# A change to a kernel

A Trainium2 kernel in raw Bass. Each change is traced through the code before it is run; then its result is given, and at the end why.

## The inputs

From the reference program:

~~~python
D_MODEL = 1024
BATCH = 1
SEQ = 512
DEPTH = 1
HEAD_DIM = 64
N_SB = 4
N_MOBA = 4
N_FOX = 4
N_DSA = 4
BRANCH_W = 4 * HEAD_DIM
N_BRANCH = 4
Q_BLOCK = 128
MOBA_BLOCK = 256
MOBA_TOPK = 3
MOBA_Q_CHUNK = 32
DSA_TOPK = 256
IDX_HEADS = 8
IDX_DIM = 32
T5_BUCKETS = 32
T5_MAX_DIST = 128
D_FF = 2816
CONV_W = 3
RMS_EPS = 1e-6
NEG_BIG = -1e30
IN_SIZES = (
    [BRANCH_W] * 3
    + [BRANCH_W] * 3
    + [BRANCH_W] * 3 + [N_FOX]
    + [BRANCH_W, HEAD_DIM, HEAD_DIM]
    + [IDX_HEADS * IDX_DIM, IDX_DIM, IDX_HEADS]
)
P_IN = int(sum(IN_SIZES))
IN_SPLITS = tuple(int(v) for v in np.cumsum(IN_SIZES)[:-1])
DEPTH_2 = 2
MIX_WIDTH = D_MODEL
N_GROUPS = 4
GROUP_WIDTH = MIX_WIDTH // N_GROUPS
EPS = 1e-6
ROPE_THETA = 10000.0
MLA_HEADS = 4
MLA_NOPE = 64
MLA_ROPE = 32
MLA_V = GROUP_WIDTH // MLA_HEADS
MLA_Q_LORA = 256
MLA_KV_LORA = 128
ATTN_BLOCK = 128
SG_HEADS = 4
SG_CHUNK = 128
SG_HALF = GROUP_WIDTH
HG_HEADS = 4
HG_KEY = 128
HG_VAL = GROUP_WIDTH // HG_HEADS
RET_QK = 64
def setup_inputs(seed=0):
    out = dict(first_inputs(seed))
    for name, value in second_inputs(seed + 1).items():
        if name != "x":
            out[name + "_2"] = value
    return out
def setup_inputs(seed=0):
    import zlib
    import numpy as np
    out = dict(_drawn_inputs(seed))
    spreads = {}
    factors = {}
    for name, (base, spread) in spreads.items():
        noise = np.random.default_rng([zlib.crc32(name.encode()), seed]).standard_normal(out[name].shape)
        drawn = base * np.exp(spread * noise) if base else spread * noise
        out[name] = __import__('jax').numpy.asarray(drawn.astype(out[name].dtype))
    for name, factor in factors.items():
        out[name] = (out[name] * factor).astype(out[name].dtype)
    return out
~~~

## The kernel

This version passes the check below. Parts that the changes do not touch are left out, as marked.

~~~python
import itertools
from contextlib import ExitStack
import numpy as np
import concourse.bass as bass
from concourse import mybir
F32 = mybir.dt.float32
F32R = mybir.dt.float32r
U8 = mybir.dt.uint8
I32 = mybir.dt.int32
ACT = mybir.ActivationFunctionType
ALU = mybir.AluOpType
AX = mybir.AxisListType
P = 128
S = 512
TT = S // P
# ... lines 16 to 18 left out
FC = FF // P
HD = 64
NH = 4
# ... lines 22 to 36 left out
              fxf=2304, dsq=2308, dsk=2564, dsv=2628, ixq=2692, ixk=2948, ixw=2980)
B_COLS = dict(cq=0, ckv=256, zu=416, zv=672, hq=928, hf=1440, hi=1952, hg=2208,
# ... lines 39 to 45 stand in the diff
A_NROWS = 32 + 2 * FC
L_ROWS = dict(ffn1=0, mix=8, q=16, kv=18, sg=19, lb=21, hg=25, ret=27, ffn2=29, ple=37)
# ... lines 48 to 122 left out
    key = [np.exp((P - 1 - p).astype(f32) * g) for g in lg]
# ... lines 124 to 143 left out
    def up(self, *what):
        self.n += self.unit
        if what:
            self.same(*what)
        return self.sem, self.unit
    def same(self, *what):
        assert what not in self.book.marks, what
        self.book.marks[what] = (self.name, self.n)
class Engine(Count):
    def at(self, *what):
        known = self.book.known
        if known is None:
            return self.sem, 1
        name, n = known.marks[what]
        return self.book.sems[name], n
    def last(self):
        return self.sem, self.n
def program(nc, x, out, k, scratch, book):
# ... lines 162 to 185 left out
    sb("between", [P, 48])
# ... lines 187 to 191 left out
    def C(name, rows=slice(0, P)):
        a, n = CONST_AT[name]
        return const[rows, a:a + n]
    spot = [0]
    def area(n, at=None):
# ... lines 197 to 236 left out
    def operand(at, n=DC):
        return chunks(ar[:, at:at + n * S], n)
    yh, yl = operand(0), operand(4096)
    mh, ml = operand(9216), operand(13312)
# ... lines 241 to 267 left out
    zu, zv = chunks(area(1024)), area(1024).rearrange("p (i d) -> p i d", i=TT)
# ... lines 269 to 285 left out
    hn = chunks(area(1024))
    hT = chunks(area(1024))
    gnt = chunks(area(1024))
# ... lines 289 to 291 left out
    sgw = area(512, scratch_at + 2184 + 1024).rearrange("p (h s) -> p h s", h=NH)
    sgwT = area(512).rearrange("p (h s) -> p h s", h=NH)
    sgb = area(P)
    sgbb = chunks(area(256))
# ... lines 296 to 310 left out
    bank = [ctx.enter_context(nc.psum_tensor(f"bank{i}", [P, S], F32)) for i in range(8)]
    SC, PT, OB = bank[4:6], bank[6], bank[7]
# ... lines 313 to 317 left out
    T = Engine(book, book.sems["tensor_done"], "tensor_done")
    V = Engine(book, book.sems["vector_done"], "vector_done")
    A = Engine(book, book.sems["scalar_done"], "scalar_done")
    Q = Engine(book, book.sems["stores"], "stores")
# ... lines 322 to 327 left out
    Q.unit = 16
    pair_of = {}
    done_at = {}
    block = ctx.enter_context(nc.Block())
    ident = C("ident")
    @block.sync
    def _(sp):
        def load(dst, src, *what):
            sp.dma_start(dst, src).then_inc(*loads.up(*what))
        def rowload(dst, src, n):
            load(dst[0:n, :], src.rearrange("(c q) -> c q", q=P))
        def piece(*parts):
            s = load_at.n % 2
            for dst, src in parts:
                if load_at.n >= 2:
                    sp.wait_ge(split, 2 * load_at.n - 2)
                sp.dma_start(dst(raw[:, s, :]), src).then_inc(landed[s], 16)
# ... lines 345 to 358 left out
        def slab(w, c0):
            whole(w, c0)
            whole(w, c0 + P)
# ... lines 362 to 365 left out
        sp.dma_start(xraw, x.rearrange("(i p) d -> p i d", p=P)).then_inc(*first_loads.up())
        sp.dma_start(const[:, :], k["const"]).then_inc(*first_loads.up("x"))
# ... lines 368 to 401 left out
        def ffn(w_gate, w_up, w_down, between=None):
# ... lines 403 to 417 left out
        up = k["w_up"][0]
        ffn(up[:, 0:FF], up[:, FF:2 * FF], k["w_down"][0])
        for l in range(LAYERS):
# ... lines 421 to 425 left out
            def tables(n):
                if n == 2:
                    sp.wait_ge(*Q.at("added", "c", DC - 1))
                    load(pos_i.bitcast(I32), k["positions_2"].to_broadcast([P, S]), "pos")
                if n == 8:
                    sp.wait_ge(*Q.at("pos_in"))
# ... lines 432 to 439 left out
            whole(w, B_COLS["ckv"] + HD)
            slab(w, B_COLS["hi"])
            slab(w, B_COLS["hq"] + 256)
            for name in ("rq", "rv", "rk"):
                slab(w, B_COLS[name])
            two_rows(at_layer("mla_w_uq"), 0, 0, NH * MLA_D)
            ukv = at_layer("mla_w_ukv").rearrange("p (h c) -> p h c", h=NH)
            def keys_or_values(i):
# ... lines 448 to 459 stand in the diff
                if n == FC + 8:
                    sp.wait_ge(*Q.at("hidden", f"g{l}", FC - 1))
# ... lines 462 to 464 left out
            for j in range(4):
                slab(pg, j * 256)
# ... lines 467 to 469 left out
        for i in range(TT):
            sp.wait_ge(*Q.at("out_ready", i))
            sp.dma_start(rows[:, i, :], outrow[:, i, :]).then_inc(*Q.up("stored", i))
        sp.wait_ge(*Q.last())
# ... lines 474 to 487 left out
    def _(pe):
        slabs = {}
        turn = [0]
        def slab_start(key, wide=False, ring=2):
            s = (turn[0] + 1) % (3 if wide else ring)
            turn[0] = s
            if s in slabs:
                pe.wait_ge(*T.at("evac", *slabs[s]))
            slabs[s] = key
            pair_of[key] = s
            return s
# ... lines 499 to 518 left out
        def gemm_fm(key, rhs, ready=None, order=range(DC), wide=False):
# ... lines 520 to 541 left out
        def gemm_half(key, rhs, b, wide=False):
# ... lines 543 to 561 left out
        def both_slots_fm(key, rhs):
# ... lines 563 to 567 left out
            ins.then_inc(*T.up("gemm", *key))
# ... lines 569 to 580 left out
        now = [0]
        def grains_fm(key, rhs, ring=2):
# ... lines 583 to 599 left out
        def grains_tm(key, rhs, ring=2):
# ... lines 601 to 625 left out
                yield "end" if tiles[0] else None
# ... lines 627 to 639 left out
        def attention(tag, score, value, mode, between=None, begun=None, behind=None):
            def scores(u):
                hh, i = u // TT, u % TT
                if u >= 2:
                    pe.wait_ge(*T.at("score_used", tag, u - 2))
                score(SC[u % 2], hh, i).then_inc(*T.up("score", tag, u))
            scores(0)
            scores(1)
            if begun:
                begun()
            for u in range(NH * TT):
                hh, i = u // TT, u % TT
                pe.wait_ge(*T.at("prob", tag, u))
                if u >= 1:
                    pe.wait_ge(*T.at("probT", tag, u - 1))
                p = (prob if mode == 1 else lprob)[:, u % 2, :]
                pt = (probT if mode == 1 else lprobT)[:, u % 2, :]
                for j in range(i + 1):
                    ins = pe.transpose(PT[:, j * P:j * P + P], p[:, j * P:j * P + P], ident)
                ins.then_inc(*T.up("turned", tag, u))
                if u + 2 < NH * TT:
                    scores(u + 2)
                if between:
                    between(u)
                pe.wait_ge(*T.at("probT", tag, u))
                r = hh % 2 * HD
                for j in range(i + 1):
                    ins = pe.matmul(OB[r:r + HD, i * P:i * P + P], value(hh, j), pt[:, j * P:j * P + P],
                                    start=(j == 0), stop=(j == i))
                ins.then_inc(*T.up("pv", tag, u))
                if behind:
                    behind(u)
# ... lines 672 to 778 left out
        def branch(key, rhs2, wide=False):
# ... lines 780 to 819 left out
        def ffn(tag, rhs, after, far, between=lambda q, kk: None):
# ... lines 821 to 827 left out
            for q in range(4):
                s = slab_start((tag, "d", q), True)
                for kk in range(FC // 2):
# ... lines 831 to 843 left out
                    def second(b):
                        for i in range(2):
                            end = kk == FC // 2 - 1 and i == 1
# ... lines 847 to 873 left out
        for l in range(LAYERS):
# ... lines 875 to 888 left out
            def rotations(key, first, n, ready):
                s = slab_start(key)
                pe.wait_ge(*T.at("evac", *ready))
# ... lines 892 to 894 left out
                ins.then_inc(*T.up("gemm", *key))
                done_at[key] = now[0]
                yield "end"
            def latent_queries(j):
# ... lines 899 to 908 left out
                else:
                    ins.then_inc(*T.up("gemm", "uq", j, l))
# ... lines 911 to 913 left out
            def latent_keys():
# ... lines 915 to 918 left out
                ins.then_inc(*T.up("gemm", "uk", l))
                done_at["uk", l] = now[0]
                yield "end"
            def latent_values():
                s = slab_start(("uv", l))
                ins = token_major(s, kv_in, piece_cols(256, 512, 256))
                piece_used(ins, "gemm", "uv", l)
# ... lines 926 to 949 stand in the diff
                done_at["sgm", l] = now[0]
                yield "end"
            stream = itertools.chain(
                grains_tm(("hi", l), xk), rotations(("rot", 2, l), NH, 1, ("ckv", l)), grains_fm(("hq", 1, l), xk),
                grains_fm(("rq", l), xk), grains_tm(("rv", l), xk), grains_fm(("rk", l), xk),
# ... lines 955 to 961 stand in the diff
                while due[0] > 0 and stop[0] != now[0]:
                    due[0] -= 1
                    if next(stream, None) == "end":
                        stop[0] = now[0]
# ... lines 966 to 1000 left out
            def recurrence_out(hh):
                r = hh % 2 * HD
                where = {(1, 0): 0, (2, 1): 1, (3, 2): 2, (2, 0): 3, (3, 1): 4, (3, 0): 5}
                if hh == 0:
                    pe.wait_ge(*T.at("evac", "hi", l))
                    pe.wait_ge(*T.at("ms_read", f"kv{l}"))
                if hh == 2:
                    pe.wait_ge(*T.at("gin", "h", 0, l))
# ... lines 1009 to 1017 left out
                ins.then_inc(*T.up("hg_pv", hh, l))
            def mean_square(tag, c, psum, src):
                pe.wait_ge(*T.at("gsq", tag, c, l))
                pe.matmul(psum[:, :], C("group"), src, start=True, stop=True).then_inc(*T.up("gms", tag, c, l))
# ... lines 1022 to 1038 left out
            def recurrence_ends():
# ... lines 1040 to 1042 left out
                mean_square("h", 1, OB, gnt[:, 0, :])
            def ret_swaps(n0):
                for n in (n0, n0 + 1):
                    src = (rq, rk)[n // 2][:, n % 2, :]
                    if n >= 2:
                        pe.wait_ge(*T.at("ret_rot", n - 2, l))
                    pe.matmul(bank[2 + n % 2][:, :], C("swap"), src, start=True, stop=True)\
                        .then_inc(*T.up("ret_swap", n, l))
# ... lines 1051 to 1056 stand in the diff
                return slice(i * P, i * P + P)
            def ret_turn():
                for c in range(2):
                    pe.wait_ge(*T.at("ret_rot", 2 + c, l))
                    for j in range(TT - 1):
                        ins = pe.transpose(bank[2 + c][:, chunk(j)], rk[:, c, chunk(j)], ident)
                    ins.then_inc(*T.up("ret_turned", c, l))
            def ret_states():
                pe.wait_ge(*T.at("ret_keys", l))
                for hh in range(NH):
                    r = hh % 2 * HD
                    for j in range(TT - 1):
                        a = (hh // 2 * 3 + j) * HD
                        ins = pe.matmul(bank[2][r:r + HD, a:a + HD], gnr[hh // 2][:, j * P + r:j * P + r + HD],
# ... lines 1071 to 1076 stand in the diff
                    ins = pe.matmul(bank[3][:, chunk(i)], heads(rk, hh)[:, chunk(i)], heads(rq, hh)[:, chunk(i)],
                                    start=True, stop=True)
                ins.then_inc(*T.up("ret_score", hh, l))
# ... lines 1080 to 1086 stand in the diff
                for i in range(TT):
                    ins = pe.matmul(bank[2][r:r + HD, chunk(i)], rv[:, i, hh * HD:hh * HD + HD], rw[:, hh % 2, chunk(i)],
# ... lines 1089 to 1091 left out
                                        rqd[r:r + HD, hh // 2, chunk(i)], start=False, stop=True)
                ins.then_inc(*T.up("ret_pv", hh, l))
# ... lines 1094 to 1117 stand in the diff
                    ret_out(2)
                    ret_out(3)
# ... lines 1120 to 1132 stand in the diff
                if (q, kk) in ((2, 5), (3, 7)):
                    c = q - 2
# ... lines 1135 to 1137 left out
                    for i in range(TT):
                        ins = pe.transpose(OB[:, i * P:i * P + P], pin[:, i, c * P:c * P + P], ident)
# ... lines 1140 to 1165 left out
    def _(act):
        def copy_pair(key, dst, scale=1.0, f=ACT.Copy):
            s = evac_start(key)
            for b in range(2):
                ins = act.activation(dst[b], bank[2 * s + b][:, :], f, scale=scale)
                ins.then_inc(*A.up(*(("evac", *key) if b == 1 else ())))
        def evac_start(key):
            act.wait_ge(*A.at("gemm", *key))
            return pair_of[key]
        def copy_tm(key, dst, f=ACT.Copy):
            copy_pair(key, [dst[:, 2 * b:2 * b + 2, :].rearrange("p i d -> p (i d)") for b in range(2)], f=f)
        def first_parts(tag, src, dst, ready="xn"):
            for i, a in enumerate(src):
                if ready:
                    act.wait_ge(*A.at(*((ready, i) if ready == "mixed" else (ready, tag, i))))
                act.activation(dst[:, i, :], a, ACT.Copy).then_inc(*A.up("xh", tag, i))
        def normed_input(tag, after, c, gain, dst, first_gain=None):
            act.wait_ge(*A.at("added", after, c))
            act.activation(dst[:, c, :], h[:, c, :], ACT.Copy, scale=gain[:, c:c + 1]).then_inc(*A.up("xh", tag, c))
# ... lines 1185 to 1206 left out
        hk8 = [h[:, i, :] for i in range(DC)]
# ... lines 1208 to 1214 stand in the diff
                if u >= 2:
                    act.wait_ge(*A.at("turned", tag, u - 2))
# ... lines 1217 to 1222 stand in the diff
                n = (u % TT + 1) * P
                act.wait_ge(*A.at("turned", tag, u))
                act.activation(lprobT[:, u % 2, 0:n], PT[:, 0:n], ACT.Copy).then_inc(*A.up("probT", tag, u))
                if between:
                    between(u)
                if u % (2 * TT) == 2 * TT - 1:
                    c = u // (2 * TT)
                    act.wait_ge(*A.at("pv", tag, u))
                    act.activation(cq[:, c, :], OB[:, :], ACT.Copy).then_inc(*A.up("o", tag, c))
        def attentions(tags, between):
# ... lines 1233 to 1241 left out
            for v in range(len(tags) * m):
# ... lines 1243 to 1247 left out
                act.activation(probT[:, u % 2, 0:n], PT[:, 0:n], ACT.Copy).then_inc(*A.up("probT", tag, u))
# ... lines 1249 to 1251 left out
        def out_half(tag, u, b):
            c = u // (2 * TT)
            act.wait_ge(*A.at("pv", tag, u))
            if b and c == 0:
                act.wait_ge(*A.at("branch_split", b - 1))
                if b >= 2:
                    act.wait_ge(*A.at("evac", "branch", b - 2, DC // 2 - 1))
            act.activation(attn[:, c, :], OB[:, :], ACT.Copy).then_inc(*A.up("o", tag, c))
            act.wait_ge(*A.last())
            act.activation(op_hi[:, b % 2 * 2 + c, :], attn[:, c, :], ACT.Copy).then_inc(*A.up("branch_first", b, c))
        def gate_on(b, g, dst):
            s = evac_start(("gate", b, g))
            if b < 3 and 4 * b + g >= 2:
                act.wait_ge(*A.at("evac", "branch", *divmod(4 * b + g - 2, DC // 2)))
            for c in range(2):
                act.activation(dst[:, c, :], bank[2 * s + c][:, :], other_table(ACT.Sigmoid))\
                    .then_inc(*A.up(*(("evac", "gate", b, g) if c else ())))
        def decay_table(hh):
            s = evac_start(("fxt", hh))
            act.wait_ge(*A.at("score_used", "mb", 4 * hh + 3))
            act.activation(bias[:, hh, :], bank[2 * s][:, :], ACT.Copy).then_inc(*A.up("evac", "fxt", hh))
        def latent_keys_in():
            s = evac_start(("dsf",))
            for a in range(2):
                act.activation(dsk[a * HD:a * HD + HD, :], bank[2 * s][0:HD, :], ACT.Copy).then_inc(*A.up())
            for a in range(4):
                act.activation(ixk[32 * a:32 * a + 32, :], bank[2 * s + 1][0:32, :], ACT.Copy).then_inc(*A.up())
            act.activation(zlog[0:NH, 0:S], bank[2 * s + 1][HD:HD + NH, :], ACT.Copy).then_inc(*A.up("evac", "dsf"))
        def latent_values_in():
            s = evac_start(("dst",))
            for b in range(2):
                src = bank[2 * s + b][:, :].rearrange("p (i d) -> p i d", i=2)
                dst = dsv[:, 2 * b:2 * b + 2, :]
                act.activation(dst[:, :, 0:HD], src[:, :, HD:P], ACT.Copy).then_inc(*A.up())
                act.activation(dst[:, :, HD:], src[:, :, P + 32:P + 40], ACT.Copy)\
                    .then_inc(*A.up(*(("evac", "dst") if b else ())))
        def stick_breaking():
# ... lines 1289 to 1301 left out
            for u in range(NH * TT):
# ... lines 1303 to 1308 left out
                act.activation(probT[:, u % 2, 0:n], PT[:, 0:n], ACT.Copy).then_inc(*A.up("probT", "sb", u))
# ... lines 1310 to 1315 left out
        for c in range(DC):
            act.wait_ge(*A.at("x_turned", c))
            act.activation(h[:, c, :], SC[c % 2][:, :], ACT.Copy).then_inc(*A.up("x_in", c))
        act.wait_ge(*A.at("cols_turned"))
        n = LAYERS * L_NROWS
        act.activation(pcol[:, 0:A_NROWS], PT[:, 0:A_NROWS], ACT.Copy).then_inc(*A.up())
        act.activation(convw.rearrange("p j c -> p (j c)"), PT[:, 128:128 + 6 * FC], ACT.Copy).then_inc(*A.up())
        act.activation(lcol[:, :], PT[:, 264:264 + n], ACT.Copy).then_inc(*A.up("cols_in"))
# ... lines 1324 to 1328 left out
        act.activation(t5_rev[0:8, 0:512], OB[0:8, :], ACT.Copy).then_inc(*A.up("t5_kept"))
# ... lines 1330 to 1341 left out
        for i in range(8):
            act.wait_ge(*A.at("flip", i))
            act.activation(bias[:, i, :], SC[i % 2][:, :], ACT.Copy).then_inc(*A.up("bias", i))
# ... lines 1345 to 1372 left out
        def ffn(tag, after, far, between=lambda n: None):
# ... lines 1374 to 1407 left out
        for l in range(LAYERS):
# ... lines 1409 to 1412 left out
            def sigmoids(j):
                act.wait_ge(*A.at("evac", "hf", j, l))
# ... lines 1415 to 1432 left out
            def rows_in(name, dst, f=ACT.Copy):
                s = evac_start((name, l))
                for i in range(TT):
                    act.activation(dst[:, i, :], bank[2 * s + i // 2][:, i % 2 * 256:i % 2 * 256 + 256], f,
                                   scale=rcol[:, i:i + 1]).then_inc(*A.up(*(("evac", name, l) if i == TT - 1 else ())))
            def level_copy(n):
# ... lines 1439 to 1443 left out
                if lv == 0 and hh >= 2:
                    act.wait_ge(*A.at("hg_pv", hh - 2, l))
# ... lines 1446 to 1449 left out
            def latent_in(n):
                for j in range(2):
                    if done_at["uq", j, l] == n:
                        s = evac_start(("uq", j, l))
                        act.wait_ge(*A.at("lvl", 3 * UNIT_LEVELS - 1, l))
                        for b in range(2):
                            ins = act.activation(qh[2 * j + b][0:MLA_D, :], bank[2 * s + b][0:MLA_D, :], ACT.Copy,
                                                 scale=MLA_D ** -0.5)
                            ins.then_inc(*A.up(*(("evac", "uq", j, l) if b else ())))
                if done_at["uk", l] == n:
                    s = evac_start(("uk", l))
                    for hh in range(NH):
                        ins = act.activation(kh[hh][0:HD, :], bank[2 * s + hh // 2][hh % 2 * HD:hh % 2 * HD + HD, :],
                                             ACT.Copy)
                        ins.then_inc(*A.up(*(("evac", "uk", l) if hh == 3 else ())))
                if done_at["uv", l] == n:
                    copy_pair(("uv", l), [a.rearrange("p i d -> p (i d)") for a in mv])
            def group_square(tag, c, dst, src):
                act.activation(dst, src, ACT.Square).then_inc(*A.up("gsq", tag, c, l))
# ... lines 1469 to 1473 left out
            act.activation(rcol[:, :], PT[:, 0:TT], ACT.Copy).then_inc(*A.up("rcol_in", l))
# ... lines 1475 to 1492 left out
            for n in range(UNITS):
# ... lines 1494 to 1498 left out
                if lv in (2, 4):
                    act.wait_ge(*A.at("off", hh, lv // 4, l))
                    if lv == 2 and hh:
                        act.wait_ge(*A.at("hg_pv", hh - 1, l))
                    a, b = (0, 512) if lv == 2 else (512, 768)
                    act.activation(off[:, a:b], PT[:, 0:b - a], ACT.Copy).then_inc(*A.up("offs", hh, lv // 4, l))
# ... lines 1505 to 1508 left out
                if n == 2:
                    act.wait_ge(*A.at("evac", "ckv", l))
                    for i, t in enumerate((gnt[:, 1, :], qtmp)):
                        act.activation(t, cq[:, i, :], ACT.Square).then_inc(*A.up("sq", f"q{l}", i))
                    act.activation(gnt[:, 0, :], ckv, ACT.Square).then_inc(*A.up("sq", f"kv{l}", 0))
# ... lines 1514 to 1526 left out
                if (hh, lv) == (2, 3):
                    act.wait_ge(*A.at("hg_pv", 1, l))
                    act.activation(hn[:, 0, :], OB[:, :], ACT.Copy).then_inc(*A.up("gin", "h", 0, l))
                    act.wait_ge(*A.last())
                    group_square("h", 0, gnt[:, 0, :], hn[:, 0, :])
# ... lines 1532 to 1541 stand in the diff
                    act.activation(dst[:, c, :], dst[:, c, :], f).then_inc(*A.up(*((name, l) if c else ())))
            def lout_first(i):
                src = (cq, zu, hgate, rgate)[i // 2][:, i % 2, :]
                act.activation(lout_operand(i)[0], src, ACT.Copy).then_inc(*A.up("xh", f"lout{l}", i))
            def between(u):
                if u == 0:
                    root(OB[:, :], "gms", "h", 1, l)
# ... lines 1549 to 1561 left out
                if u in (6, 10):
                    act.wait_ge(*A.at("ret_pv", 1 if u == 6 else 3, l))
                    act.activation(gnr[0], bank[2][:, :], ACT.Copy).then_inc(*A.up("gin", "r", u // 10, l))
# ... lines 1565 to 1574 left out
                for name, dst in (("rg", rgate), ("hg", hgate)):
                    if done_at[name, l] == LATENT + u - 1:
# ... lines 1577 to 1592 stand in the diff
                normed_input(f"f2{l}", f"lout{l}", c, lgain(l, "ffn2"), yh)
            ffn(f"g{l}", f"f2{l}", True)
            for c in range(DC):
                if c == 6:
                    act.wait_ge(*A.at("early_used", f"g{l}"))
                    for n in range(2):
                        act.wait_ge(*A.at("p_turned", l, n))
                        act.activation(op_hi[:, n, :], OB[:, :], ACT.Copy).then_inc(*A.up("p_first", l, n))
# ... lines 1601 to 1607 left out
            for j in range(4):
                act.wait_ge(*A.at("evac", "gate", f"p{l}", j))
# ... lines 1610 to 1640 left out
    def _(v):
        def evac_start(key):
            v.wait_ge(*V.at("gemm", *key))
            return pair_of[key]
        def last():
            v.wait_ge(*V.last())
        def tt(out, a, b, op, *what):
            v.tensor_tensor(out, a, b, op).then_inc(*V.up(*what))
# ... lines 1649 to 1684 left out
        def norm(tag, src, dst, g, first=None, second=None):
            rstd(SC[0][:, :], (tag,))
            for i in range(len(src) + 1):
                if i < len(src):
                    stt(dst[i], src[i], g[:, i:i + 1], nrm[:, 1, :], ALU.mult, ALU.mult, "xn", tag, i)
                if i and first is not None:
# ... lines 1691 to 1697 stand in the diff
                last()
                v.tensor_reduce(stat[:, u % 2, 0:1], SC[u % 2][:, 0:n], AX.X, ALU.max).then_inc(*V.up())
                last()
                ts(stat[:, u % 2, 1:2], stat[:, u % 2, 0:1], -1.0, None, ALU.mult, None, "negmax", tag, u)
            def shares(u):
                n = (u % TT + 1) * P
                v.wait_ge(*V.at("score_used", tag, u))
                v.reciprocal(stat[:, u % 2, 3:4], stat[:, u % 2, 2:3]).then_inc(*V.up())
                last()
                ts(lprob[:, u % 2, 0:n], lprob[:, u % 2, 0:n], stat[:, u % 2, 3:4], None, ALU.mult, None,
                   "prob", tag, u)
# ... lines 1709 to 1714 stand in the diff
                    shares(u + 1)
                between(u)
        def attentions(runs, between):
            m = NH * TT
            def peak(w):
# ... lines 1720 to 1728 left out
                if tag == "fx" and i == 0:
                    v.wait_ge(*V.at("evac", "fxt", hh))
# ... lines 1731 to 1760 left out
        def gate_branch(b, g, gate, tmp):
            s = evac_start(("branch", b, g))
            v.wait_ge(*V.at("evac", "gate", b, g))
# ... lines 1764 to 1814 left out
        for u in range(NH * TT):
            n = (u % TT + 1) * P
            sp, pr, z = soft[:, u % 2, 0:n], prob[:, u % 2, 0:n], SC[u % 2][:, 0:n]
# ... lines 1818 to 1823 left out
            v.tensor_tensor_scan(pr[:, ::-1], sp[:, ::-1], sp[:, ::-1], 0.0, ALU.add, ALU.bypass).then_inc(*V.up())
# ... lines 1825 to 1830 left out
        v.wait_ge(*V.at("evac", "dst"))
# ... lines 1832 to 1934 left out
        def gated(tag, after, far, between=lambda n: None):
# ... lines 1936 to 2023 left out
        for l in range(LAYERS):
# ... lines 2025 to 2102 left out
            def masked(n):
                hh, lv, _ = place(n)
                v.wait_ge(*V.at("lvl", n, l))
                if lv == 3:
                    v.wait_ge(*V.at("lvl_used", n - 1, l))
                if lv == 3 and hh >= 2:
                    v.wait_ge(*V.at("hg_pv", hh - 2, l))
                last()
                v.memset(stat[:, 0, 3:4], 0.0).then_inc(*V.up())
                m = levels[:, lv * P:lv * P + P][:, None, :].to_broadcast([P, TT, P])
                v.copy_predicated(scT[:, hh % 2, :].rearrange("p (i t) -> p i t", i=TT), m,
                                  SC[n % 2][:, :].rearrange("p (i t) -> p i t", i=TT)).then_inc(*V.up("lvl_used", n, l))
            def rotated(n):
                for j in range(3):
                    if done_at["rot", j, l] == n:
                        s = evac_start(("rot", j, l))
                        for i in range(1 if j == 2 else 2):
                            x0 = kpe if j == 2 else qh[2 * j + i][64:96, :]
                            t0 = qtmp[64:96, :]
                            last()
                            tt(t0, bank[2 * s + i][64:96, :], rope[64:96, 3, :], ALU.mult)
                            tt(x0, x0, rope[64:96, 2, :], ALU.mult)
                            last()
                            tt(x0, x0, t0, ALU.add)
                        V.same("evac", "rot", j, l)
            def recurrence_normed(c):
                rstd_last(("h", c, l))
                stt(hn[:, c, :], hn[:, c, :], g("hg")[:, c:c + 1], nrm[:, 1, :], ALU.mult, ALU.mult, "hn", c, l)
# ... lines 2131 to 2139 left out
            for n in range(UNITS):
# ... lines 2141 to 2151 left out
                if n == 1:
                    s = evac_start(("ckv", l))
                    tt(ckv, bank[2 * s][:, :], hrstd, ALU.mult)
# ... lines 2155 to 2161 stand in the diff
                if lv == 3 and hh < NH - 1:
                    tail(hh + 1)
                if lv == 5 and hh < NH - 1:
                    carried(hh + 1)
                if n == 5:
                    rstd_first(OB[:, :], (f"q{l}",))
# ... lines 2168 to 2177 left out
                if n == 15:
                    rstd_last((f"kv{l}",), None, hn[:, 1, :], gnt[:, 1, :])
                    stt(ckv, ckv, g("kv")[:, 0:1], hn[:, 1, :], ALU.mult, ALU.mult, "xn", f"kv{l}", 0)
                if n == 17:
                    rest(f"kv{l}", 0, ckv, op_hi[:, 2, :], op_lo[:, 2, :])
                if done_at["hq", 1, l] == n - 1:
                    rows_out(("hq", 1, l), hq[:, 2:4, :])
                if done_at["rq", l] == n - 1:
# ... lines 2186 to 2192 stand in the diff
                    recurrence_normed(0)
# ... lines 2194 to 2201 stand in the diff
                    t0 = rw[:, n % 2, :]
                    v.wait_ge(*V.at("ret_swap", n, l))
# ... lines 2204 to 2219 left out
            def gated_group(c):
                rstd(bank[3][:, :], ("r", c, l))
                stt(gnr[1], bank[2][:, :], g("ret")[:, c:c + 1], nrm[:, 1, :], ALU.mult, ALU.mult)
                last()
                v.wait_ge(*V.at("rg", l))
                tt(rgate[:, c, :], rgate[:, c, :], gnr[1], ALU.mult, "gout", "r", c, l)
            def between(u):
                for name, dst in (("zu", zu), ("rg", rgate), ("hg", hgate)):
# ... lines 2228 to 2239 stand in the diff
                    for c in range(2):
                        y = sgy[:, c, :]
                        last()
                        stt(y.rearrange("p (i t) -> p i t", i=TT),
                            bank[2 * s + c][:, :].rearrange("p (i t) -> p i t", i=TT),
                            g("sg")[:, c:c + 1], sgbb[:, c:c + 1, :].to_broadcast([P, TT, P]), ALU.mult, ALU.add)
                    V.same("evac", "sgm", l)
                    last()
                    for c in range(2):
# ... lines 2249 to 2260 stand in the diff
                        tt(rqd[:, c, :].rearrange("p (i t) -> p i t", i=TT),
# ... lines 2262 to 2268 stand in the diff
                    for j in (1, 2):
                        last()
                        for c in range(2):
                            stt(ret_state[:, c, j, :], ret_state[:, c, j - 1, :], R("chunk", c, 1), sums_of[:, c, j, :],
# ... lines 2273 to 2284 stand in the diff
                    layer_norm(2 * u - 11)
                if u == 10:
# ... lines 2287 to 2295 left out
                    last()
# ... lines 2297 to 2315 stand in the diff
            def ple_in(q):
                if q == 3:
                    for n in range(2):
                        v.wait_ge(*V.at("p_first", l, n))
                        tt(op_lo[:, n, :], OB[:, :], op_hi[:, n, :].bitcast(F32), ALU.subtract, "p_split", l, n)
# ... lines 2321 to 2382 left out
~~~

## The check

Each version is built for the chip and then run in the instruction-level simulator with its race detector on. The run must end, and the outputs must be finite and agree with the reference within bounds. A version can fail by a data race, a semaphore race, a deadlock, NaN or inf, wrong values, a read of memory that it has not written, or a refusal by the build. The simulator fills memory that was never written with NaN and refuses most reads of bytes that still belong to an earlier tile.

## Change 1, to the kernel above

~~~diff
--- before.py
+++ after.py
@@ -39,7 +39,7 @@
               rq=2464, rk=2720, rv=2976, rg=3232)
 SB_BEHIND = ("mbq", "mbk", "mbv", "dsq", "ix", "dst", "fxq", "fxk")
 ROUNDS = [(2 * u, 2 * u + 1) for u in range(16)] + [(32 + u,) for u in range(16)]
-LOUT_ORDER = (6, 0, 4, 5, 2, 3, 7, 1)
+LOUT_ORDER = (6, 0, 7, 4, 5, 2, 3, 1)
 UNITS = NH * UNIT_LEVELS
 LATENT = 100
 A_ROWS = dict(mix=0, ffn=8, fin1=16, fin2=24, conv_b=32)
@@ -448,12 +448,11 @@
                 return (lambda slot: slot[:, 256 * i:256 * i + 256].rearrange("p (h c) -> p h c", h=NH),
                         ukv[:, :, i * HD:i * HD + HD])
             piece(keys_or_values(0), keys_or_values(1))
-            for name in ("zu", "zv"):
-                slab(w, B_COLS[name])
-            sp.wait_ge(*Q.at("hn", 1, l))
+            slab(w, B_COLS["zu"])
+            sp.wait_ge(*Q.at("gms", "h", 1, l))
             load(sgw, at_layer("sg_w_s").rearrange("(h t) s -> t h s", h=NH))
             load(sgb[0:NH, :], at_layer("sg_b_s"), "sg", l)
-            for name in ("rg", "hg"):
+            for name in ("zv", "rg", "hg"):
                 slab(w, B_COLS[name])
             proj("lout", at_layer("w_out"))
             def ple_input(n):
@@ -926,24 +925,23 @@
                 done_at["uv", l] = now[0]
                 yield "end"
             def spatial_weights():
-                s = slab_start(("sgw", l), False, 1)
                 pe.wait_ge(*T.at("sg", l))
                 for i in range(NH):
-                    pe.transpose(bank[2 * s][:, i * P:i * P + P], sgw[:, i, :], ident)
+                    ins = pe.transpose(bank[3][:, i * P:i * P + P], sgw[:, i, :], ident)
+                ins.then_inc(*T.up("sgw_turned", l))
+            def spatial_biases():
+                pe.wait_ge(*T.at("ret_prefix", l))
                 hs = C("headsel", slice(0, NH)).rearrange("p (c q) -> p c q", c=2)
                 for c in range(2):
-                    ins = pe.matmul(bank[2 * s + 1][:, c * P:c * P + P], hs[:, c, :], sgb[0:NH, :], start=True,
-                                    stop=True)
-                ins.then_inc(*T.up("gemm", "sgw", l))
-                done_at["sgw", l] = now[0]
-                yield "end"
+                    ins = pe.matmul(bank[2][:, c * P:c * P + P], hs[:, c, :], sgb[0:NH, :], start=True, stop=True)
+                ins.then_inc(*T.up("sgb_spread", l))
             def spatial_mix():
                 s = slab_start(("sgm", l), False, 1)
                 pe.wait_ge(*T.at("zv_normed", l))
                 for c in range(2):
-                    for hh in (2 * c, 2 * c + 1):
-                        r = hh % 2 * HD
-                        for i in range(TT):
+                    for i in range(TT):
+                        for hh in (2 * c, 2 * c + 1):
+                            r = hh % 2 * HD
                             ins = pe.matmul(bank[2 * s + c][r:r + HD, i * P:i * P + P],
                                             zv[:, i, hh * HD:hh * HD + HD], sgwT[:, hh, :], start=True, stop=True)
                 ins.then_inc(*T.up("gemm", "sgm", l))
@@ -955,7 +953,7 @@
                 latent_queries(0), latent_queries(1), latent_keys(), rotations(("rot", 0, l), 0, 2, ("uq", 0, l)),
                 rotations(("rot", 1, l), 2, 2, ("uq", 1, l)), latent_values(), grains_fm(("zu", l), xk, 1),
                 grains_tm(("zv", l), xk, 1), grains_fm(("rg", l), xk, 1), grains_fm(("hg", l), xk, 1),
-                spatial_weights(), spatial_mix())
+                spatial_mix())
             stop, due = [None], [0]
             def fill(n):
                 due[0] += n
@@ -1051,6 +1049,8 @@
             def score_mla(o, hh, i):
                 if hh == 0 and i < 2:
                     pe.wait_ge(*T.at("lvl_used", UNITS - 2 + i, l))
+                if hh == 2 and i == 0:
+                    pe.wait_ge(*T.at("evac", "rot", 1, l))
                 qk(o, qh[hh][0:MLA_D, :], kh[hh][0:MLA_D, :], i)
                 return diagonal(o, i, "causal")
             def chunk(i):
@@ -1071,6 +1071,8 @@
                                         rv[:, j, hh * HD:hh * HD + HD], start=True, stop=True)
                 ins.then_inc(*T.up("ret_states", l))
             def ret_score(hh):
+                if hh == 0:
+                    pe.wait_ge(*T.at("sgwT", l))
                 if hh:
                     pe.wait_ge(*T.at("ret_w", hh - 1, l))
                 for i in range(TT):
@@ -1080,7 +1082,7 @@
             def ret_out(hh):
                 r = hh % 2 * HD
                 if hh == 0:
-                    pe.wait_ge(*T.at("ret_prefix", l))
+                    pe.wait_ge(*T.at("sgbb", l))
                 if hh == 2:
                     pe.wait_ge(*T.at("gout", "r", 0, l))
                 pe.wait_ge(*T.at("ret_w", hh, l))
@@ -1094,24 +1096,32 @@
             def centred(c):
                 pe.wait_ge(*T.at("gin", "r", c, l))
                 pe.matmul(bank[2][:, :], R("centre"), gnr[0], start=True, stop=True).then_inc(*T.up("centred", c, l))
-            grains = {0: 2, 1: 2, 2: 2, 3: 2, 4: 2, 5: 2, 6: 2, 7: 2, 8: 2, 9: 2, 10: 2, 11: 1, 12: 1}
+            grains = {0: 2, 1: 2, 2: 2, 3: 2, 4: 2, 5: 2, 6: 2, 7: 2, 8: 1, 9: 2, 10: 1, 11: 1, 12: 1, 13: 1}
+            new_tile = (2, 5, 8, 13)
             def between(u):
                 now[0] = LATENT + u
-                if u < 2:
-                    ret_swaps(2 * u)
+                if u == 0:
+                    pe.wait_ge(*T.at("evac", "rot", 1, l))
+                    ret_swaps(0)
+                if u not in new_tile and u in grains:
+                    fill(1)
+                if u == 1:
+                    ret_swaps(2)
                 if u == 2:
                     ret_turn()
                 if u == 3:
                     ret_states()
+                    spatial_weights()
                 if 4 <= u < 8:
                     ret_score(u - 4)
+                if u == 4:
+                    spatial_biases()
                 if u in (7, 11):
                     centred(u // 11)
                 if u in (8, 12):
                     if u == 8:
                         pe.wait_ge(*T.at("ret_w", 3, l))
                     mean_square("r", u // 12, bank[3], gnr[1])
-                fill(1)
                 if u in (5, 6):
                     ret_out(u - 5)
                 if u == 10:
@@ -1120,13 +1130,13 @@
                 if u == 0:
                     pe.wait_ge(*T.at("ms_read", "h", 1, l))
             def behind_values(u):
-                fill(grains.get(u, 0) - 1)
-            for key in (("uv", l), ("rot", 1, l)):
+                fill(grains.get(u, 0) - (u not in new_tile and u in grains))
+            for key in ("uk", l), ("rot", 0, l):
                 pe.wait_ge(*T.at("evac", *key))
             pe.wait_ge(*T.at("k_rot", l))
             attention(f"ml{l}", score_mla, lambda hh, j: mv[j // 2][:, j % 2, hh * HD:hh * HD + HD], 2, between,
                       recurrence_ends, behind_values)
-            assert done_at["sgm", l] == LATENT + 12, done_at
+            assert done_at["hg", l] == LATENT + 12 and done_at["sgm", l] == LATENT + 13, done_at
             turn[0] = 1
             proj(f"lout{l}", [lout_operand(i) for i in range(DC)], LOUT_ORDER, f"f2{l}")
             def ple_turn(q, kk):
@@ -1208,7 +1218,7 @@
         n8 = [normed[:, i, :] for i in range(DC)]
         def two(a):
             return [a[:, 0, :], a[:, 1, :]]
-        def attention(tag, between):
+        def attention(tag, between, begun=None):
             def expo(u):
                 n = (u % TT + 1) * P
                 act.wait_ge(*A.at("negmax", tag, u))
@@ -1217,6 +1227,8 @@
                 act.activation(lprob[:, u % 2, 0:n], SC[u % 2][:, 0:n], ACT.Exp, bias=stat[:, u % 2, 1:2],
                                accum_out=stat[:, u % 2, 2:3]).then_inc(*A.up("score_used", tag, u))
             expo(0)
+            if begun:
+                begun()
             for u in range(NH * TT):
                 if u + 1 < NH * TT:
                     expo(u + 1)
@@ -1532,10 +1544,11 @@
                 if (hh, lv) == (2, 6):
                     root(PT[:, :], "gms", "h", 0, l)
             latent_in(UNITS - 1)
-            act.wait_ge(*A.at("hg_pv", 3, l))
-            act.activation(hn[:, 1, :], OB[:, :], ACT.Copy).then_inc(*A.up("gin", "h", 1, l))
-            act.wait_ge(*A.last())
-            group_square("h", 1, gnt[:, 0, :], hn[:, 1, :])
+            def begun():
+                act.wait_ge(*A.at("hg_pv", 3, l))
+                act.activation(hn[:, 1, :], OB[:, :], ACT.Copy).then_inc(*A.up("gin", "h", 1, l))
+                act.wait_ge(*A.last())
+                group_square("h", 1, gnt[:, 0, :], hn[:, 1, :])
             def gelu_or_silu(name, dst, f):
                 act.wait_ge(*A.at("evac", name, l))
                 for c in range(2):
@@ -1577,16 +1590,17 @@
                         gelu_or_silu(name, dst, other_table(ACT.Silu))
                         ln_exp()
                 if u == 14:
-                    act.wait_ge(*A.at("gout", "r", 0, l))
-                    act.wait_ge(*A.at("gout", "h", 1, l))
-                    for i in (6, 0, 4, 5):
+                    act.wait_ge(*A.at("gout", "r", 1, l))
+                    for i in (6, 0, 7):
                         lout_first(i)
                 if u == 15:
+                    act.wait_ge(*A.at("gout", "h", 1, l))
+                    for i in (4, 5):
+                        lout_first(i)
                     act.wait_ge(*A.at("sg_out", 1, l))
-                    act.wait_ge(*A.at("gout", "r", 1, l))
-                    for i in (2, 3, 7):
+                    for i in (2, 3):
                         lout_first(i)
-            attention(f"ml{l}", between)
+            attention(f"ml{l}", between, begun)
             act.wait_ge(*A.at("o", f"ml{l}", 1))
             lout_first(1)
             for c in range(DC):
@@ -1691,7 +1705,7 @@
                     rest(tag, i - 1, dst[i - 1], first[:, i - 1, :], second[:, i - 1, :])
         hk8 = [h[:, i, :] for i in range(DC)]
         n8 = [normed[:, i, :] for i in range(DC)]
-        def attention(tag, between):
+        def attention(tag, between, begun=None):
             def peak(u):
                 n = (u % TT + 1) * P
                 v.wait_ge(*V.at("score", tag, u))
@@ -1709,6 +1723,8 @@
             for u in range(NH * TT):
                 if u == 0:
                     peak(0)
+                    if begun:
+                        begun()
                     shares(0)
                 if u + 1 < NH * TT:
                     peak(u + 1)
@@ -2155,7 +2171,7 @@
                     tt(kpe, bank[2 * s + 1][64:96, :], hrstd[64:96, :], ALU.mult, "evac", "ckv", l)
                 if n == 2:
                     sums(1)
-                if n == 6:
+                if n == 9:
                     sums(2)
                 if n == 11:
                     sums(3)
@@ -2186,7 +2202,10 @@
                     rows_out(("rq", l), rq)
                 if done_at["rk", l] == n - 1:
                     rows_out(("rk", l), rk, HD ** -0.5)
-                rotated(n - 1)
+                if n == 8:
+                    rotated(done_at["rot", 2, l])
+                if n == UNITS - 1:
+                    rotated(done_at["rot", 0, l])
                 if (hh, lv) == (3, 0):
                     rstd_first(PT[:, :], ("h", 0, l))
                 if (hh, lv) == (3, 2):
@@ -2194,8 +2213,9 @@
                 if n == 3 * UNIT_LEVELS + 1:
                     for i in range(NH):
                         v.tensor_copy(kh[i][64:96, :], kpe).then_inc(*V.up(*(("k_rot", l) if i == NH - 1 else ())))
-            rotated(UNITS - 1)
-            masked(UNITS - 1)
+                if n == UNITS - 1:
+                    masked(n)
+            assert done_at["rot", 1, l] in (UNITS - 2, UNITS - 1)
             def ret_rotated(n0):
                 for n in (n0, n0 + 1):
                     x0 = (rq, rk)[n // 2][:, n % 2, :]
@@ -2228,12 +2248,6 @@
                     if done_at[name, l] == LATENT + u - 1:
                         last()
                         rows_out((name, l), dst)
-                if done_at["sgw", l] == LATENT + u - 1:
-                    s = evac_start(("sgw", l))
-                    tt(sgwT, bank[2 * s][:, :].rearrange("p (h t) -> p h t", h=NH),
-                       C("tril")[:, None, :].to_broadcast([P, NH, P]), ALU.mult)
-                    v.tensor_copy(sgbb.rearrange("p c t -> p (c t)"), bank[2 * s + 1][:, 0:2 * P])\
-                        .then_inc(*V.up("evac", "sgw", l))
                 if done_at["sgm", l] == LATENT + u - 1:
                     s = evac_start(("sgm", l))
                     v.wait_ge(*V.at("zu", l))
@@ -2249,12 +2263,10 @@
                         tt(zu[:, c, :], zu[:, c, :], sgy[:, c, :], ALU.mult, "sg_out", c, l)
                 if u == 0:
                     rstd_first(OB[:, :], ("h", 1, l))
-                if u == 1:
-                    recurrence_normed(1)
                 if u < 2:
                     ret_rotated(2 * u)
-                if u in (9, 14):
-                    gated_group(u // 14)
+                if u in (9, 13):
+                    gated_group(u // 13)
                 if u == 2:
                     for c in range(2):
                         last()
@@ -2262,7 +2274,9 @@
                            rq[:, c, :].rearrange("p (i t) -> p i t", i=TT),
                            R("query", c)[:, None, :].to_broadcast([P, TT, P]), ALU.mult)
                 if u == 3:
-                    v.wait_ge(*V.at("ret_states", l))
+                    v.wait_ge(*V.at("sgw_turned", l))
+                    tt(sgwT, bank[3][:, :].rearrange("p (h t) -> p h t", h=NH),
+                       C("tril")[:, None, :].to_broadcast([P, NH, P]), ALU.mult, "sgwT", l)
                     sums_of = bank[2][:, 0:6 * HD].rearrange("p (c j d) -> p c j d", c=2, j=3)
                     for c in range(2):
                         v.tensor_copy(ret_state[:, c, 0, :], sums_of[:, c, 0, :]).then_inc(*V.up())
@@ -2273,12 +2287,18 @@
                                 ALU.mult, ALU.add, *(("ret_prefix", l) if j + c == 3 else ()))
                 if 4 <= u < 8:
                     w = u - 4
+                    if w == 0:
+                        v.wait_ge(*V.at("sgb_spread", l))
+                        v.tensor_copy(sgbb.rearrange("p c t -> p (c t)"), bank[2][:, 0:2 * P])\
+                            .then_inc(*V.up("sgbb", l))
                     v.wait_ge(*V.at("ret_score", w, l))
                     if w >= 2:
                         v.wait_ge(*V.at("ret_pv", w - 2, l))
                     tt(rw[:, w % 2, :].rearrange("p (i t) -> p i t", i=TT),
                        bank[3][:, :].rearrange("p (i t) -> p i t", i=TT),
                        R("within", w)[:, None, :].to_broadcast([P, TT, P]), ALU.mult, "ret_w", w, l)
+                if u == 4:
+                    recurrence_normed(1)
                 if u in (6, 7):
                     v.wait_ge(*V.at("evac", "zv", l))
                     layer_norm(2 * u - 12)
@@ -2297,19 +2317,19 @@
                     for i in range(TT):
                         ts(zv[:, i, :], zv[:, i, :], sgst[:, i, 3:4], None, ALU.mult, None)
                     V.same("zv_normed", l)
-                if u == 12:
+                if u == 14:
                     v.wait_ge(*V.at("hg", l))
                     last()
                     for c in range(2):
                         tt(hgate[:, c, :], hgate[:, c, :], hn[:, c, :], ALU.mult, "gout", "h", c, l)
                 if u == 15:
-                    for i in (6, 0, 4, 5):
+                    for i in (6, 0, 7, 4, 5):
                         lout_rest(i)
             def lout_rest(i):
                 src = (cq, zu, hgate, rgate)[i // 2][:, i % 2, :]
                 rest(f"lout{l}", i, src, *lout_operand(i))
-            attention(f"ml{l}", between)
-            for i in (2, 3, 7, 1):
+            attention(f"ml{l}", between, lambda: rotated(done_at["rot", 1, l]))
+            for i in (2, 3, 1):
                 lout_rest(i)
             proj(f"lout{l}", f"f2{l}", g("ffn2"), yh, yl)
             gated(f"g{l}", f"f2{l}", True)
~~~

### Trace

1. Hunks in order.
- `LOUT_ORDER`: operand 7 moves to third.
- sync: the `sgw`/`sgb` load goes before `zv` and waits for `gms h 1` instead of `hn 1`.
- PE: `spatial_weights` leaves the stream for bank 3 (`sgw_turned`). `spatial_biases` is new, in bank 2 (`sgb_spread`). The `spatial_mix` loops swap.
- PE waits: `rot 1` before score hh 2, `sgwT` before `ret_score(0)`, `sgbb` before `ret_out(0)`. Grains are re-dealt, and the waits before attention change from `uv`/`rot 1` to `uk`/`rot 0`.
- ACT: `begun` runs after `expo(0)`. Lout copies are regrouped at u=14 and 15.
- V: `sums(2)` goes to n=9, `rot 2` to n=8, `rot 0` to UNITS-1, `rot 1` into `begun`. `recurrence_normed(1)` goes to u=4, `gated_group(1)` to 13, the hg gate to 14.

2. Can the moved sync wait deadlock? The sync queue issues `zu`, then waits for `gms h 1`, which PE issues in `recurrence_ends`. That needs `gsq h 1` from ACT's `begun`, behind `expo(0)`. `expo(0)` needs `negmax 0`, from V's `peak(0)`, from PE's `scores(0)`. PE issues scores 0 and 1 before `begun()`, so the chain ends. `zv` data is not wanted before that point if `zv` starts after `zu` inside attention.

3. Bank 3 at u=3. `ret_turn` wrote banks 2 and 3 at u=2. `ret_states` begins with `pe.wait_ge(*T.at("ret_keys", l))`, and `spatial_weights` follows on the same queue, so the transposed keys have been read if that mark covers both banks. The mark's line is left out. The transposes put 4 x 128 fp32 columns in one 2 KiB bank, which fits. V waits for `sgw_turned`, reads bank 3 and marks `sgwT`; `ret_score(0)` waits for that mark before writing bank 3.

4. V's removed wait `ret_states`: the wait on `sgw_turned` is a later count of the same tensor semaphore. The Trainium skill's TensorE page says matmuls complete in program order, so bank 2's sums are also finished.

5. Bank 2 at u=4. `spatial_biases` waits for `ret_prefix`, whose increment is V's last read of the sums (j=2, c=1). It writes 256 columns. V waits for `sgb_spread`, copies and marks `sgbb`. `ret_out(0)` at u=5 waits for `sgbb`. Its operands are `hs` and `sgb` on 4 partitions, as before, and "sg" is awaited at u=3.
Cycle? PE between(4) needs V between(3), which needs PE between(3). PE between(5) needs V between(4), and V's `shares(5)` needs score 5, issued in PE's trip 3. No cycle.

6. `uv` wait removed: can PE read `mv` too early? `pv` 0 waits for `probT` 0 on ACT's semaphore. ACT issues it after `latent_in(UNITS - 1)` on a strict FIFO queue, so its count includes evac `uv`, provided `uv` ended by UNITS-1. The old code awaited that evacuation before attention, and the filling in the units is not in the diff. With the asserted `rot 1` in UNITS-2 or UNITS-1 and one "end" per trip, `rot 1` must be at UNITS-2 and `uv` at UNITS-1.

7. `rot 1`: V rotates it after `peak(0)`. PE's between(0) waits for `evac rot 1` before `ret_swaps(0)` touches banks 2 and 3, and scores of hh 2 start at u=8 with their own wait. V reaches it without any later PE work. `rot 0`: V does it at UNITS-1 before `masked(n)`. PE's `uv` may reuse its slot at UNITS-1; V's earlier waits concern units PE has already issued. Score 0 needs `rot 0`, which PE now awaits. `rot 2` at n=8: `rq` reuses its slot only after all of `hq 1`; the exact unit is in lines left out.

8. ACT `expo(0)` no longer follows the wait for `hg_pv 3`. Could it overwrite what the recurrence reads? If `recurrence_out(3)` is issued before `scores(0)`, the `score`→`negmax` chain covers it. Its place and the address of `lprob` are left out. OB is not reused before `gsq h 1`, which follows ACT's copy.

9. Grains. u=2..4 gives 6, u=5..7 gives 6, u=8..12 gives 1+2+1+1+1=6, u=13 gives 1. This matches three equal tiles `zv`, `rg`, `hg`, then `sgm`, and both asserts. New tiles open in `behind_values` at 2, 5, 8, 13, where between(u) on V (on ACT for `zv`, at 5) evacuates the previous tile. At u=13 PE waits for evac `hg` from V between(13), which needs score 14, issued at PE trip 12. No cycle. `zv` ending at 4 is evacuated at 5, before `layer_norm` at 6.

10. `spatial_mix` swap: every matmul is its own start/stop group and the two heads write partitions 0-63 and 64-127. Nothing accumulates, so clearing written bits costs nothing.

11. `recurrence_normed(1)` at u=4: the printed work of u=1..3 (rotations, `rqd`, states) calls no norm, and the next `rstd` is at 9. `hn[:,1]` is read at u=14 after `last()`. The old wait for its mark (`hn 1`) on the sync queue is gone.

12. `gated_group(1)` at 13: PE issues `gms r 1` at 12. V waits for `rg`, whose silu follows its evacuation at 8. ACT's root for r 1 lies in left-out lines; the pairing `u // 12` on PE matches a root at trip 12, and nothing printed places it later.

13. Tail. `hg` is evacuated by V at 13, silu by ACT at 13, gate at 14. `sgm` ends at 13, so V writes `sg_out` at 14. ACT at 14 awaits only `gout r 1` (V 13) and at 15 awaits V 14. V at 15 splits 6,0,7,4,5, then 2,3,1, covering all eight once in `LOUT_ORDER`. `sgy` is now written before `hn` is last read at u=14; an overlap would harm, but the areas of `sgy` and `lout_operand(7)` are left out.

14. The `sgw` load against V's still-running `rot 1` work: no printed line shows that `gms h 1` orders it. Harm needs `sgw` to overlap `qtmp` or `qh`; those addresses are not printed. `gnt[:,0]`'s last read is the `gms` matmul itself.

15. Weighing: every new bank use has a closing wait, and no cycle appears. The riskiest access is the earlier bank 2/3 use at u=3 and 4, closed by the `ret_keys`, `sgwT`, `ret_prefix` and `sgbb` waits. The remaining doubt is SBUF overlap in unseen areas, which would appear as a data race or, where the accesses are ordered, as wrong values. The forecast is a pass.

Verdict before the run: it passes the check (chance of passing: 73 in 100).

### Result

The version passed the check. It also gave the right result on a Trainium2 chip.

## Why change 1 passed

A near version deadlocked:

~~~text
DeadlockException: Deadlock detected!
simulate(): machine quiescent with 47 timeline(s) still parked — deadlock:
  core 0 I-1042: parked on SemWait { wait: SyncWait { sync_type: semaphore, id: 101, ant_name: Some("vector_done"), wait_mode: sem_ge_imm, wait_value: Some(1194), wait_reg: None }, receive_overhead_ns: 0 }
  core 0 I-13915: parked on SemWait { wait: SyncWait { sync_type: semaphore, id: 107, ant_name: Some("loads"), wait_mode: sem_ge_imm, wait_value: Some(608), wait_reg: None }, receive_overhead_ns: 29 }
  core 0 I-23465: parked on SemWait { wait: SyncWait { sync_type: semaphore, id: 101, ant_name: Some("vector_done"), wait_mo
~~~

From that version to this one:

~~~diff
--- before.py
+++ after.py
@@ -449,10 +449,9 @@
                         ukv[:, :, i * HD:i * HD + HD])
             piece(keys_or_values(0), keys_or_values(1))
-            for name in ("zu", "zv"):
-                slab(w, B_COLS[name])
-            sp.wait_ge(*Q.at("hn", 1, l))
+            slab(w, B_COLS["zu"])
+            sp.wait_ge(*Q.at("gms", "h", 1, l))
             load(sgw, at_layer("sg_w_s").rearrange("(h t) s -> t h s", h=NH))
             load(sgb[0:NH, :], at_layer("sg_b_s"), "sg", l)
-            for name in ("rg", "hg"):
+            for name in ("zv", "rg", "hg"):
                 slab(w, B_COLS[name])
             proj("lout", at_layer("w_out"))
~~~

The weak place is the sync queue's wait before the `sgw`/`sgb` load. In this version PE's `spatial_weights()` runs at u=3 and waits on `T.at("sg", l)`, and V at u=3 waits on `sgw_turned`. `recurrence_normed(1)`, which makes `hn 1`, runs on V only at u=4. The near version kept `sp.wait_ge(*Q.at("hn", 1, l))`. That gives a cycle: PE waits for the load, the load for V's u=4 work, and V's u=3 work for PE's transposes.

The near version's message fits: one instruction is parked on `vector_done` at 1194 (likely the sync wait for `hn 1`) and one on `loads` at 608 (likely PE's wait for `sg`). The third, again on `vector_done`, is cut off. The message names no engines.

`sp.wait_ge(*Q.at("gms", "h", 1, l))` breaks the cycle. PE issues that matmul in `recurrence_ends`, called as `begun()` after `scores(0)` and `scores(1)` and before trip 0. Its printed wait is for ACT's `gsq h 1`, which comes behind `expo(0)`, V's `peak(0)` and the recurrence's `hg_pv 3`, so nothing printed from u=3 or u=4 is in the chain. The load now also precedes `zv`. Whether that reordering alone is needed was not run. The rule is from the code: in-order queues with waits must form no cycle.

The trace in hindsight. The forecast was right. Step 2 decided it: it followed `gms h 1` back through `gsq`, `expo(0)` and `peak(0)` to scores issued before `begun()`. It did not say that `hn 1`, now made at u=4, would have closed a cycle with the u=3 work. The recount of step 9 holds: 6, 6, 6 and 1 grains. Steps 3, 6, 7, 8, 12, 13 and 14 rested partly on left-out lines. For this run the result settles the overlap doubts of steps 8, 13 and 14 and the bank 3 doubt of step 3: the race detector found nothing, and the chip gave the right result.

To carry over. When the work that makes a value moves to a later trip, list every queue that still waits on its mark, DMA queues included. Check that no load behind such a wait feeds an earlier trip.
